# A change to a kernel

A Trainium2 kernel in Tile. Each change is traced through the code before it is run; then its result is given, and at the end why.

## The inputs

From the reference program:

~~~python
D_MODEL = 1024
BATCH = 1
SEQ = 1024
DEPTH = 1
CTX_LEN = 256
GRID_W = 64
D_MIX = 1024
HEAD_DIM = 64
N_Q_HEADS = 8
N_KV_HEADS = 2
Q_PER_KV = N_Q_HEADS // N_KV_HEADS
D_ATTN = N_Q_HEADS * HEAD_DIM
D_KV = N_KV_HEADS * HEAD_DIM
N_GM_GROUPS = 8
GM_GROUP_DIM = 64
D_GM = N_GM_GROUPS * GM_GROUP_DIM
CHUNK = 128
Q_BLOCK = 128
D_IN = D_ATTN + 2 * D_KV + 2 * D_GM
ROPE_THETA = 10000.0
N_EXPERTS = 16
CAPACITY_FACTOR = 2
EXPERT_FF = 2048
EPS = 1e-6
kernel_name = "hybrid_gqa_gmlp_ecmoe_dit_layer"
_drawn_inputs = setup_inputs
def setup_inputs(seed: int = 0) -> dict:
    key = jax.random.key(seed)
    ks = jax.random.split(key, 21)
    f32 = jnp.float32
    L = DEPTH
    def nrm(k, shape, s):
        return jax.random.normal(k, shape, f32) * s
    return {
        "x": nrm(ks[0], (BATCH, SEQ, D_MODEL), 1.0),
        "c": nrm(ks[1], (BATCH, D_MODEL), 1.0),
        "ctx": nrm(ks[2], (BATCH, CTX_LEN, D_MODEL), 1.0),
        "c_ctx": nrm(ks[3], (D_MODEL,), 1.0),
        "w_mod": nrm(ks[4], (L, D_MODEL, 6 * D_MODEL), D_MODEL ** -0.5),
        "b_mod": nrm(ks[5], (L, 6 * D_MODEL), 0.02),
        "g_mix": 1.0 + nrm(ks[6], (L, D_MODEL), 0.02),
        "g_ffn": 1.0 + nrm(ks[7], (L, D_MODEL), 0.02),
        "w_in": nrm(ks[8], (L, D_MODEL, D_IN), D_MODEL ** -0.5),
        "q_gain": 1.0 + nrm(ks[9], (L, HEAD_DIM), 0.02),
        "k_gain": 1.0 + nrm(ks[10], (L, HEAD_DIM), 0.02),
        "v_gain": 1.0 + nrm(ks[11], (L, D_GM), 0.02),
        "w_s": nrm(ks[12], (L, N_GM_GROUPS, CHUNK, CHUNK), CHUNK ** -0.5),
        "b_s": 1.0 + nrm(ks[13], (L, N_GM_GROUPS, CHUNK), 0.02),
        "w_out": nrm(ks[14], (L, D_MIX, D_MODEL), D_MIX ** -0.5),
        "w_router": nrm(ks[15], (L, D_MODEL, N_EXPERTS), D_MODEL ** -0.5),
        "w1": nrm(ks[16], (L, N_EXPERTS, D_MODEL, EXPERT_FF), D_MODEL ** -0.5),
        "w3": nrm(ks[17], (L, N_EXPERTS, D_MODEL, EXPERT_FF), D_MODEL ** -0.5),
        "w2": nrm(ks[18], (L, N_EXPERTS, EXPERT_FF, D_MODEL), EXPERT_FF ** -0.5),
        "g_final": 1.0 + nrm(ks[19], (D_MODEL,), 0.02),
    }
def setup_inputs(seed=0):
    import zlib
    import numpy as np
    out = dict(_drawn_inputs(seed))
    spreads = {}
    factors = {'ctx': 4.481,
     'g_mix': 2.947,
     'g_ffn': 2.778,
     'q_gain': 8.0,
     'k_gain': 8.0,
     'v_gain': 4.111,
     'b_s': 3.405,
     'g_final': 2.832}
    for name, (base, spread) in spreads.items():
        noise = np.random.default_rng([zlib.crc32(name.encode()), seed]).standard_normal(out[name].shape)
        drawn = base * np.exp(spread * noise) if base else spread * noise
        out[name] = __import__('jax').numpy.asarray(drawn.astype(out[name].dtype))
    for name, factor in factors.items():
        out[name] = (out[name] * factor).astype(out[name].dtype)
    return out
~~~

## The kernel

This version passes the check below. Parts that the changes do not touch are left out, as marked.

~~~python
from contextlib import ExitStack
from itertools import chain
import concourse.bass as bass
import concourse.tile as tile
from concourse import mybir
from concourse._compat import with_exitstack
F32 = mybir.dt.float32
F32R = mybir.dt.float32r
BF = mybir.dt.bfloat16
I32 = mybir.dt.int32
AF = mybir.ActivationFunctionType
OP = mybir.AluOpType
AX = mybir.AxisListType
PSUM = bass.MemoryType.PSUM
P = 128
D = 1024
S = 1024
CTX = 256
NT = S // P
NC = CTX // P
NK = NT + NC
DJ = D // P
HD = 64
NQ = 8
NKV = 2
QPK = NQ // NKV
NE = 16
CAP = 128
FF = 2048
EPS = 1e-6
BIG = 4096.0
def rows(ap, r0, nr, c0, nc_):
    w = ap.shape[-1]
    return bass.AP(tensor=ap.tensor, offset=ap.offset + r0 * w + c0,
                   ap=[[w, P], [P * w, nr // P], [1, nc_]])
def bcast(ap, n):
    return bass.AP(tensor=ap.tensor, offset=ap.offset, ap=[[0, P], [1, n]])
@with_exitstack
def layer(ctx: ExitStack, tc: tile.TileContext, a, out, dbg=None):
    nc = tc.nc
    dbg = dbg or {}
    def pool(name, bufs=1, side=None, **kw):
        return tc.alloc_tile_pool(name=name, bufs=bufs, side=side, reuse_waits="tile", **kw)
# ... lines 44 to 48 left out
    def w_pair():
        return [[whl.tile([P, 2, 512], F32R, name=n) for n in ("whi", "wlo")] for _ in range(2)]
    def w_part(pair, jj):
        return [w[:, jj % 2, :] for w in pair[jj // 2]]
    ident = consts.tile([P, P], F32, name="ident")
# ... lines 54 to 56 left out
    sel4 = consts.tile([4, 2], F32, name="sel4")
    nc.vector.tensor_add(sel4, ident[:4, 0:2], ident[:4, 2:4])
    mhalf = consts.tile([P, 20], F32, name="mhalf")
    nc.vector.memset(mhalf, -0.5)
    junk = consts.tile([P, 1], F32, name="junk")
    onec = consts.tile([P, 1], F32, name="onec")
    nc.vector.memset(onec, 1.0)
    def rsqrt_mean(dst, ss, n, w):
        nc.vector.tensor_scalar(dst, ss, 1.0 / n, EPS, op0=OP.mult, op1=OP.add)
        nc.gpsimd.tensor_tensor(dst, dst, mhalf[:, :w], op=OP.pow)
    NV = 32 + 48 + 8
    colv = consts.tile([P, NV], F32, name="colv")
    csil = consts.tile([P, DJ, 2], F32, name="csil")
    c4 = consts.tile([P, DJ, 4], F32R, name="c4")
    modc = consts.tile([P, 16, 2], F32, name="modc")
    modl = consts.tile([P, 32], F32, name="modl")
    B1, B2 = modc[:, 0:8, :], modl[:, 8:16]
    G1 = consts.tile([P, DJ, 2], F32, name="G1")
    G2 = consts.tile([P, DJ], F32, name="G2")
    wr = consts.tile([P, DJ, NE], F32, name="wr")
    brow = consts.tile([P, NE], F32, name="brow")
    affs = consts.tile([P, NT, NE], F32, name="affs")
    gate = consts.tile([P, NE], F32, name="gate")
    idx = consts.tile([P, NE], I32, name="idx")
    mixp = pool("mixp")
    HA = [mixp.tile([P, 2, DJ, P], F32R, name=f"H{i}") for i in range(2)]
    gms = pool("gms")
    def gm_tile(dt):
        return gms.tile([P, 4096], dt, name="gm")
    kvp = pool("kvp")
    K1 = kvp.tile([P, NKV, NK * P], F32R, name="K1")
    V = kvp.tile([P, NK * NKV, HD], F32, name="V")
    cosG, sinG = (kvp.tile([P, NT, 2, 32], F32, name=n) for n in ("cosG", "sinG"))
    QD = [kvp.tile([P, NQ, 2, HD], F32, name="qd")]
    pa = pool("pa", 1)
    HL = [kvp.tile([P, 4, DJ, P], F32R, name="HL0")]
    def h1_tiles(dt):
        return [kvp.tile([P, 4, DJ, P], dt, name=n) for n in ("HL1", "HH1")]
    def h_part(w, t):
        return (HA[t // 2][:, t % 2] if t < 4 else HH1[:, t - 4]) if w == 0 else HL[t // 4][:, t % 4]
# ... lines 97 to 100 left out
    vecs = xs.tile([NV, P], F32, name="vecs")
# ... lines 102 to 104 left out
    pv = psA.tile([P, 512], F32, name="tp", bufs=3)
# ... lines 106 to 109 left out
    def split_to(hi, lo, src, eng=None):
        nc.scalar.copy(hi, src)
        (eng or nc.vector).tensor_tensor(lo, src, hi.bitcast(F32), op=OP.subtract)
    XS = {}
    gm4 = gm_tile(F32)
    def x_load(kt):
        XS[kt] = gm4[:, (kt - 4) * D:(kt - 3) * D] if 4 <= kt < 8 else xs.tile(
            [P, D], F32, name="x", bufs=4)
        nc.sync.dma_start(XS[kt], a["x"][kt * P:(kt + 1) * P, :] if kt < NT else
                          a["ctx"][(kt - NT) * P:(kt - NT + 1) * P, :])
    def x_prep(kt):
        x = XS[kt]
        jk = xs.tile([P, D], BF, name="jk")
        r = xs.tile([P, 1], F32, name="r", bufs=3)
        nc.scalar.activation(jk, x, AF.Square, accum_out=r)
        rsqrt_mean(r, r, D, 1)
        yield
        nc.vector.tensor_scalar(x, x, r, None, op0=OP.mult)
        yield
    def x_steps(kts):
        gs = [x_prep(kt) for kt in kts]
        next(gs[0])
        for g, g2 in zip(gs, gs[1:] + [iter(())]):
            next(g2, None)
            yield
            next(g)
            yield
    def modulate(g, n, j):
        i = 1 if g == 2 else 0
        pt = psA.tile([P, 512], F32, name="tp", bufs=3)[:, :n * P]
        for t in range(n):
            nc.tensor.transpose(pt[:, t * P:(t + 1) * P], XS[g * 4 + t][:, j * P:(j + 1) * P], ident)
        h = xs.tile([P, 512], F32, name="h", bufs=2)[:, :n * P]
# ... lines 143 to 149 left out
    def kv_group(g, side, steps):
        n = 2 if g == 2 else 4
        ps = [psA.tile([P, 512], F32, name="pj", bufs=4) for _ in range(n)]
        modulate(g, n, 0)
        modulate(g, n, 1)
        for j in range(DJ):
            if j + 2 < DJ:
                modulate(g, n, j + 2)
            for t in range(n):
# ... lines 159 to 162 left out
                nc.tensor.matmul(ps[t][:, :256], hl, wkv[j // 4][0][:, j % 4, :], start=False, stop=(j == DJ - 1))
            for _ in range(steps):
                next(side, None)
        for t in range(n):
            kt = g * 4 + t
            nc.scalar.copy(kraw[:, kt], ps[t][:, :128].rearrange("p (g d) -> p g d", g=NKV))
            nc.scalar.copy(V[:, kt * NKV:(kt + 1) * NKV], ps[t][:, 128:256].rearrange("p (g d) -> p g d", g=NKV))
    pm1 = psA.tile([P, 512], F32, name="pk", bufs=1)[:, :32].rearrange("p (b i) -> p b i", i=2)
    wraw = [rawp.tile([P, 4, 512], F32, name="raw") for _ in range(2)]
# ... lines 172 to 174 left out
    wraw += [rawp.tile([P, 4, 512], F32, name="raw") for _ in range(2)]
    CB = (2, 3, 0, 1)
    def mod_load(n):
        nc.sync.dma_start(wraw[n], rows(a["w_mod"], n % 2 * 512, 512, CB[n // 2] * 512, 512))
    def mod_rows(n):
        jh = n % 2
        if jh == 0:
            XS["pr"] = psA.tile([P, 512], F32, name="pj", bufs=4)
# ... lines 183 to 191 left out
    def mod_columns(n, pr):
        mr = xs.tile([P, 512], F32, name="h", bufs=2)[:4]
        nc.vector.tensor_copy(mr, pr[:4, :])
        for b in range(4):
            nc.tensor.matmul(pm1[:, CB[n] * 4 + b, :], mr[:, b * P:(b + 1) * P], sel4, start=True, stop=True)
# ... lines 197 to 208 left out
    for n in range(8):
        mod_rows(n)
        if n == 2:
            pv = psA.tile([P, 512], F32, name="tp", bufs=3)
# ... lines 213 to 240 left out
    wraw = [rawp.tile([P, 4, 512], F32, name="raw") for _ in range(2)]
# ... lines 242 to 244 left out
    def w_steps():
        for jh in range(2):
            for jj in range(4):
                split_to(*w_part(wb[jh], jj), wraw[jh][:, jj, :], nc.gpsimd)
                yield
    wkv = [[w.rearrange("p a b -> p (a b)").rearrange("p (j c) -> p j c", j=4) for w in h] for h in wkv]
    cosT, sinT = (pa.tile([P, NT, 32], F32, name=n) for n in ("cosT", "sinT"))
    qgb = pa.tile([P, 2, 32], F32, name="qgb")
    kgb = pa.tile([P, HD], F32, name="kgb")
    vgb = pa.tile([P, 512], F32, name="vgb")
    wsT = pa.tile([P, 8, P], F32, name="wsT")
    kraw = pa.tile([P, NK, NKV, HD], F32, name="kraw")
# ... lines 257 to 264 left out
    HHC = gmc[:, 0]
# ... lines 266 to 273 left out
    wsr = pq_.tile([P, 8, P], F32, name="kr")
    nc.sync.dma_start(wsr, a["w_s"].rearrange("g i j -> i g j"))
    NS = 3 * NT
    C0 = (768 + 512, 768, 0)
    plan = {}
    def at(s, k, f, *args):
        plan.setdefault((s, k), []).append((f, args))
    wst = [wb, [None, None], [None, None]]
    wrest = rawp.tile([P, 4, 512], F32, name="raw")
    def w_load(n, jh, jj):
        r0 = jh * 512 + jj * P
        nc.sync.dma_start(wrest[:, jj, :], a["w_in"][r0:r0 + P, C0[n]:C0[n] + 512])
    def w_split(n, jh, jj):
        if jj == 0:
            wst[n][jh] = w_pair()
        split_to(*w_part(wst[n][jh], jj), wrest[:, jj, :], nc.vector if jh and jj % 2 == 0 else nc.gpsimd)
# ... lines 290 to 296 left out
    wg = rawp.tile([P, 4, 512], F32, name="raw")
    gs = {}
    def g_load(n):
        if n < 64:
            cb, j = divmod(n, DJ)
            nc.sync.dma_start(wg[:, n % 4, :], a["w_mod"][j * P:(j + 1) * P, 2048 + cb * 512:2560 + cb * 512])
    def g_unit(n):
        cb, j = divmod(n, DJ)
        if n < 64:
            if j == 0:
                gs[cb] = pq_.tile([P, 512], F32, name="g", bufs=2)
# ... lines 308 to 312 left out
        if j == 2 and cb:
            gs["pm"] = psA.tile([P, 512], F32, name="pk", bufs=1)
# ... lines 315 to 330 left out
    def k_norm(step):
        kv = kraw.rearrange("p t g d -> p (t g) d")
        if step == 0:
            ks["big"] = pq_.tile([P, NK, NKV, HD], F32, name="big")
            ks["ss"] = pq_.tile([P, NK * NKV], F32, name="kss")
            nc.scalar.activation(ks["big"], kraw, AF.Square)
        big, ss = ks["big"], ks["ss"]
        if step == 1:
            nc.vector.tensor_reduce(out=ss, in_=big.rearrange("p t g d -> p (t g) d"), axis=AX.X, op=OP.add)
            rsqrt_mean(ss, ss, HD, NK * NKV)
        if step == 2:
            nc.vector.tensor_tensor(kv, kv, ss.unsqueeze(2).to_broadcast([P, NK * NKV, HD]), op=OP.mult)
        if step == 3:
            nc.vector.tensor_tensor(kv, kv, kgb[:, None, :].to_broadcast([P, NK * NKV, HD]), op=OP.mult)
        if step == 4:
            ks["kr"] = pq_.tile([P, NT, NKV * 2, 32], F32, name="kr")
# ... lines 347 to 359 left out
    def k_pair(t2, step):
        if step == 0:
            kd = ks["kd"] = pq_.tile([P, 2, NKV, 2, HD], F32, name="vp")
# ... lines 363 to 366 left out
        if step == 1:
            pk = psA.tile([P, 512], F32, name="tp", bufs=3)
# ... lines 369 to 374 left out
        if step == 2:
            nc.scalar.copy(kc, ks["pk"])
        if step == 3:
            nc.vector.tensor_sub(kc[HD:], ks["pk"][HD:], kc[HD:].bitcast(F32))
# ... lines 379 to 383 left out
    def ws_transposed():
        for h in range(2):
            pw = psA.tile([P, 512], F32, name="tp", bufs=3)
            for g in range(4):
                nc.tensor.transpose(pw[:, g * P:(g + 1) * P], wsr[:, h * 4 + g, :], ident)
            nc.scalar.copy(wsT[:, h * 4:h * 4 + 4, :], pw.rearrange("p (g i) -> p g i", g=4))
    at(0, 7, ws_transposed)
    ps = {}
    vst = {}
    def v_norm(t):
        vg = vst[t] = pq_.tile([P, 512], F32, name="vv", bufs=2)
        nc.scalar.activation(vg, ps[t], AF.Gelu)
        sq = pq_.tile([P, 512], BF, name="jk")
        r = vst["r", t] = pq_.tile([P, 1], F32, name="r", bufs=2)
        nc.scalar.activation(sq, vg, AF.Square, accum_out=r)
        rsqrt_mean(r, r, 512, 1)
    def v_gain(t):
        if t % 2 == 0:
            vst["vp"] = pq_.tile([P, 8, 2, 64], F32, name="vp")
        nc.vector.scalar_tensor_tensor(vst["vp"][:, :, t % 2, :], vst[t].rearrange("p (g d) -> p g d", g=8),
                                       vst["r", t], vgb.rearrange("p (g d) -> p g d", g=8), op0=OP.mult, op1=OP.mult)
    def v_mix(t, hf):
        pm = vst["pm", hf] = psA.tile([P, 512], F32, name="tp", bufs=3).rearrange("p (g s d) -> p g s d", g=4, s=2)
        for gg in range(4):
            nc.tensor.matmul(pm[:, gg], wsT[:, hf * 4 + gg, :], vst["vp"][:, hf * 4 + gg], start=True, stop=True)
    def v_bias(t, hf):
        for s_ in range(2):
            nc.vector.tensor_tensor(
                gmall[t + s_].rearrange("p (g d) -> p g d", g=8)[:, hf * 4:hf * 4 + 4, :], vst["pm", hf][:, :, s_, :],
                bsc[:, hf * 4:hf * 4 + 4].unsqueeze(2).to_broadcast([P, 4, 64]), op=OP.add)
# ... lines 414 to 422 left out
    def u_gate(s):
        u = pq_.tile([P, 512], F32, name="vv", bufs=2)
        nc.scalar.activation(u, ps[s], AF.Gelu)
        nc.gpsimd.tensor_tensor(gmall[s - NT], gmall[s - NT], u, op=OP.mult)
# ... lines 427 to 429 left out
    def q_tables():
        g = qgb[:, None].to_broadcast([P, NT, 2, 32])
        nc.gpsimd.tensor_tensor(cosG, cosT.unsqueeze(2).to_broadcast([P, NT, 2, 32]), g, op=OP.mult)
        nc.gpsimd.tensor_tensor(sinG, sinT.unsqueeze(2).to_broadcast([P, NT, 2, 32]), g, op=OP.mult)
    at(14, 7, q_tables)
    qst = {}
    def q_norm(t):
        if t == 0:
            qst["tmp"] = pq_.tile([P, NK, NKV, HD], F32, name="big").rearrange("p t g d -> p (t g d)")
        sq = qst["tmp"][:, :512]
        nc.scalar.activation(sq, ps[2 * NT + t], AF.Square)
        ss = qst["ss", t] = kvp.tile([P, NQ], F32, name="ss", bufs=2)
        nc.vector.tensor_reduce(out=ss, in_=sq.rearrange("p (h d) -> p h d", h=NQ), axis=AX.X, op=OP.add)
        rsqrt_mean(ss, ss, HD, NQ)
    def q_gain(t):
        if t < NT - 1:
            qn = pq_.tile([P, NQ, HD], F32, name="vv", bufs=2)
        else:
            qn = pb_.tile([P, 512], F32, name="pf", bufs=4).rearrange("p (h d) -> p h d", h=NQ)
# ... lines 449 to 457 left out
    def q_rotate(t):
        qn = qst[t]
        xv = qn.rearrange("p h (s i) -> p h s i", s=2)
        if t % 4 == 0:
            w = mixp.tile([P, 2048], F32, name=f"H{t // 4}")
            qall.extend(w[:, i * 512:(i + 1) * 512] for i in range(4))
        dv = qall[t].rearrange("p (h s i) -> p h s i", h=NQ, s=2)
        ts = qst["tmp"][:, 512:1024] if t < NT - 1 else pb_.tile([P, 512], F32, name="pf", bufs=4)
# ... lines 466 to 478 left out
    def small_loads():
        nc.sync.dma_start(qgb.rearrange("p s i -> p (s i)"), bcast(a["q_gain"], HD))
        nc.sync.dma_start(wr, a["w_router"].rearrange("(j p) e -> p j e", p=P))
# ... lines 482 to 484 left out
    QAB = [[hflat[0][:, 2560:3072], hflat[0][:, 3072:3584]], [hflat[0][:, 3584:], hflat[1][:, 3584:]]]
    VH, VL = (hflat[i][:, :(1 + 2 * NK * NKV) * HD] for i in (1, 2))
    def k_second(g):
        nc.scalar.copy(K2[:HD, g], K1[:HD, g])
    def k_ones():
        nc.gpsimd.memset(K2[HD:].bitcast(F32), 1.0 / HD)
    def exp_table():
        nc.scalar.activation(junk, onec, AF.Exp)
    def v_ones():
        for w, val in ((VH, 1.0), (VL, 0.0)):
            w = w.rearrange("p (b d) -> p b d", d=HD)
            nc.gpsimd.memset(w[:, ::2, :].bitcast(F32), val)
    def v_split():
        hi, lo = (w.rearrange("p (b d) -> p b d", d=HD)[:, 1::2, :] for w in (VH, VL))
        split_to(hi, lo, V)
# ... lines 500 to 505 left out
    HORD = (0, 2, 1, 3)
    U = {}
    def head(u, psum, tags):
        ptile = lambda k: psum.tile([P, 512], F32, name=tags[k][0], bufs=tags[k][1])
# ... lines 510 to 520 left out
        QA, QB = QAB[0][u % 2], QAB[1][u % 2]
        nc.scalar.copy(QA, pq)
        nc.vector.tensor_sub(QB[:HD], pq[:HD], QA[:HD].bitcast(F32))
        yield
        mx = kvp.tile([P, QPK, 3], F32, name="mx", bufs=2)
# ... lines 526 to 542 left out
        m4 = kvp.tile([P, QPK], F32, name="m4", bufs=2)
# ... lines 544 to 546 left out
        for h in range(QPK):
            nc.tensor.transpose(pmx[:, h * P:(h + 1) * P], m4[:, h:h + 1].to_broadcast([P, P]), ident)
            yield
        nc.scalar.copy(QB[HD:], pmx[HD:])
        U[u] = (QA, QB)
    h0 = head(0, psA, (("tp", 3), ("tp", 3)))
    def head0(n):
        for _ in range(n):
            next(h0, None)
    for sk in ((18, 6), (19, 2), (19, 3), (19, 4), (19, 5), (20, 0)) + tuple(
            (s, k) for s in (20, 21, 22) for k in (2, 4, 6, 7)) + ((23, 0), (23, 3), (23, 4), (23, 5), (23, 6), (23, 6)):
        at(*sk, head0, 1)
    for s in range(NS):
        n, t = divmod(s, NT)
        p = ps[s] = psA.tile([P, 512], F32, name="pj", bufs=4)
        hh, hl = h_part(0, t), h_part(1, t)
        for j in range(DJ):
# ... lines 564 to 566 left out
            nc.tensor.matmul(p, hl[:, j, :], hi, start=False, stop=(j == DJ - 1))
            for f, args in plan.pop((s, j), ()):
                f(*args)
    for sk in sorted(plan):
        for f, args in plan[sk]:
            f(*args)
    for _ in h0:
        pass
# ... lines 575 to 579 left out
    psA.release()
    def dump(name, tl):
        if name in dbg:
            nc.gpsimd.dma_start(dbg[name], tl)
    psB = pool("psB", 1, space=PSUM)
    gtp = pool("gtp", side="right")
    gt1b = pb_.tile([P, D], F32, name="gt1b")
    gt2b = gtp.tile([P, D], F32, name="gt2b")
    def gates():
        nc.vector.scalar_tensor_tensor(G2, modl[:, 16:24], 1.0, gffnc, op0=OP.add, op1=OP.mult)
        pr = psB.tile([P, 512], F32, name="tp", bufs=2)
# ... lines 591 to 596 left out
        for c0, dst in ((0, gt1b), (24, gt2b)):
            for hf in range(2):
                pb = psB.tile([P, 512], F32, name="tp", bufs=2)
                for jj in range(4):
                    j = c0 + hf * 4 + jj
                    nc.tensor.transpose(pb[:, jj * P:(jj + 1) * P], modl[:, j:j + 1].to_broadcast([P, P]), ident)
                nc.scalar.copy(dst[:, hf * 512:(hf + 1) * 512], pb)
                yield
    def scores(u, kt):
        QA, QB = U[u]
        g = u % NKV
        pst = psB.tile([P, 512], F32, name="st", bufs=2)
        nc.tensor.matmul(pst, K1[:, g, kt * P:(kt + 1) * P], QA, start=True, stop=False)
        nc.tensor.matmul(pst, K2[:, g, kt * P:(kt + 1) * P], QB, start=False, stop=True)
        pf = pb_.tile([P, 512], F32, name="pf", bufs=4)
        nc.scalar.activation(pf, pst, AF.Exp, scale=HD ** -0.5)
        ph = pb_.tile([P, 512], F32R, name="ph", bufs=LAG + 1)
        if kt % 2 or kt == 4 or (u == 0 and kt == 0):
            nc.scalar.copy(ph, pf)
        else:
            nc.vector.tensor_copy(ph, pf)
        pl = pb_.tile([P, 512], F32R, name="pl", bufs=LAG + 1)
        (nc.vector if kt in PL_DVE else nc.gpsimd).tensor_tensor(pl, pf, ph.bitcast(F32), op=OP.subtract)
        return ph, pl
    def values(u, k, ph, pl):
        t, g = divmod(u, NKV)
        if k == 0:
            U["po", u] = psB.tile([P, 512], F32, name="po", bufs=2)
        po = U["po", u]
        b = (k * NKV + g) * 2 * HD
        for o, blk in enumerate((slice(b + HD, b + 3 * HD), slice(b, b + 2 * HD))):
            sl = slice(o * 256, (o + 1) * 256)
            for n, (st, mv) in enumerate(((VH, ph), (VL, ph), (VH, pl))):
                nc.tensor.matmul(po[:, sl], st[:, blk], mv[:, sl], start=(k == 0 and o == 0 and n == 0),
                                 stop=(k == NK - 1 and n == 2), skip_group_check=True)
        if k == NK - 1:
            del U["po", u], U[u]
            rec = pb_.tile([P, 256], F32, name="rec", bufs=1)
            nc.scalar.copy(rec[:HD], po[HD:, 0:256])
            nc.scalar.copy(rec[HD:], po[:HD, 256:512])
            U["rec"] = nc.vector.reciprocal(rec, rec)
            dst = qall[t][:, g * 256:(g + 1) * 256]
# ... lines 639 to 641 left out
    def w_out(cb, jh, later=None):
        raw = rawp.tile([P, 4, 512], F32, name="raw")
# ... lines 644 to 656 left out
    NU = NT * NKV
    LAG = 4
    PL_DVE = (2, 6)
# ... lines 660 to 690 left out
    w4 = [raw4.tile([P, 4, 512], F32R, name="raw") for _ in range(2)]
# ... lines 692 to 694 left out
    upper = pc_.tile([P, P], BF, name="upper")
# ... lines 696 to 698 left out
    ones_bf = pc_.tile([P, P], BF, name="ones_bf")
    nc.vector.memset(ones_bf, 1.0)
    slots = rt.tile([P, CAP], F32, name="slots")
    nc.gpsimd.iota(slots, pattern=[[1, CAP]], base=-int(BIG), channel_multiplier=0,
                   allow_small_or_imprecise_dtypes=True)
    info = rt.tile([P, NT, NE, 5], BF, name="info")
    pos = rt.tile([P, NT, NE], F32, name="pos")
    for t in range(NT):
        nc.vector.memset(info[:, t, :, 0:1], float(t))
    pio = pc_.tile([P, 1], F32, name="pio")
    nc.gpsimd.iota(pio, pattern=[[0, 1]], base=0, channel_multiplier=1, allow_small_or_imprecise_dtypes=True)
    nc.vector.tensor_copy(info[:, :, :, 1], pio[:, :, None].to_broadcast([P, NT, NE]))
    def cleaners(x, n):
        d = n // 2
        while d:
            y = pc_.tile([NE, CAP], F32, name="bit", bufs=4)
            xv, yv = (v.rearrange("e (b s d) -> e b s d", s=2, d=d) for v in (x, y))
            nc.vector.tensor_tensor(yv[:, :, 0, :], xv[:, :, 0, :], xv[:, :, 1, :], op=OP.max)
            nc.vector.tensor_tensor(yv[:, :, 1, :], xv[:, :, 0, :], xv[:, :, 1, :], op=OP.min)
            x = y
            d //= 2
            yield
        return x
    TOP = {}
    def sort_chunk(t, src):
        h = CAP // 2
        l = pc_.tile([NE, CAP], F32, name="l", bufs=2)
        for i in range(h // 8):
# ... lines 727 to 729 left out
            if i < h // 8 - 1:
                for k in range(2):
                    sk = src[:, k * h:(k + 1) * h]
                    nc.vector.match_replace(out=sk, in_to_replace=m8[k], in_values=sk, imm_value=-1.0)
            yield
        x = pc_.tile([NE, CAP], F32, name="bit", bufs=4)
# ... lines 736 to 739 left out
        if 0 < t < NT - 1:
            y = pc_.tile([NE, CAP], F32, name="bit", bufs=4)
# ... lines 742 to 744 left out
        if t < NT - 1:
            y = pc_.tile([NE, CAP], F32, name="top", bufs=2)
# ... lines 747 to 750 left out
    def c_load(t):
        xr = pc_.tile([P, D], F32, name="xr", bufs=3)
        nc.sync.dma_start(xr, a["x"][t * P:(t + 1) * P, :])
        mh = pc_.tile([P, DJ, P], F32R, name="mh", bufs=2)
        ml = pc_.tile([P, DJ, P], F32R, name="ml", bufs=2)
        split_to(mh[:, :4, :], ml[:, :4, :], qall[t].rearrange("p (j t) -> p j t", j=4), nc.gpsimd)
        pt = psC.tile([P, 512], F32, name="tp", bufs=2)
        for jj in range(4):
            nc.tensor.transpose(pt[:, jj * P:(jj + 1) * P], gmall[t][:, jj * P:(jj + 1) * P], ident)
        split_to(mh[:, 4:, :], ml[:, 4:, :], pt.rearrange("p (j t) -> p j t", j=4))
        return xr, mh, ml
    def c_proj(ps, mh, ml, cb, js):
        for j in js:
            hi, lo = w_part(wob[cb][j // 4], j % 4)
            nc.tensor.matmul(ps, mh[:, j, :], hi, start=(j == 0), stop=False)
            nc.tensor.matmul(ps, mh[:, j, :], lo, start=False, stop=False)
            nc.tensor.matmul(ps, ml[:, j, :], hi, start=False, stop=(j == DJ - 1))
    def c_half(t, cb, ps, xr, sq):
        sl = slice(cb * 512, (cb + 1) * 512)
        nc.vector.tensor_add(xr[:, sl], ps, xr[:, sl])
        jk = pc_.tile([P, 512], BF, name="jk", bufs=1)
# ... lines 772 to 777 left out
        nc.scalar.dma_start(acc[t * P:(t + 1) * P, :], xr)
        xn = pc_.tile([P, D], F32, name="xn", bufs=2)
        (nc.vector if t == NT - 1 else nc.gpsimd).tensor_scalar(xn, xr, sq[:, 2:3], None, op0=OP.mult)
        nc.scalar.dma_start(xn2d[t * P:(t + 1) * P, :], xn)
    def c_logits(hf, xr, pl):
        pt = psC.tile([P, 512], F32, name="tp", bufs=2)
        for jj in range(4):
            nc.tensor.transpose(pt[:, jj * P:(jj + 1) * P], xr[:, (hf * 4 + jj) * P:(hf * 4 + jj + 1) * P], ident)
        xT = pc_.tile([P, 4, P], F32, name="xT", bufs=2)
        (nc.vector if hf else nc.scalar).__getattribute__("tensor_copy" if hf else "copy")(
            xT, pt.rearrange("p (j t) -> p j t", j=4))
        for jj in range(4):
            j = hf * 4 + jj
            nc.tensor.matmul(pl[:, :NE], xT[:, jj, :], wr[:, j, :], start=(j == 0), stop=(j == DJ - 1))
    def c_soft(t, pl, r, dst):
        lg = pc_.tile([P, NE], F32, name="lg", bufs=2)
        st = pc_.tile([P, 4], F32, name="stt", bufs=2)
        nc.vector.scalar_tensor_tensor(lg, pl[:, :NE], r, brow, op0=OP.mult, op1=OP.add)
        nc.vector.tensor_reduce(out=st[:, 0:1], in_=lg, axis=AX.X, op=OP.max, negate=True)
        nc.scalar.activation(lg, lg, AF.Exp, bias=st[:, 0:1], accum_out=st[:, 1:2])
        TOP["st"] = st[:, 1:2]
        nc.vector.reciprocal(st[:, 2:3], st[:, 1:2])
        nc.vector.tensor_scalar(affs[:, t, :], lg, st[:, 2:3], None, op0=OP.mult)
        pT = psC.tile([P, 512], F32, name="pr", bufs=3)
        nc.tensor.transpose(pT[:NE, :P], affs[:, t, :], ident)
        nc.vector.tensor_copy(dst, pT[:NE, :P])
    ld, run = {0: c_load(0)}, iter(())
    back = None
    for t in range(NT + 1):
        if t < NT:
            xr, mh, ml = ld.pop(t)
            ps = psC.tile([P, 512], F32, name="pj", bufs=3)
            c_proj(ps, mh, ml, 0, range(DJ))
        if back is not None:
            tb, xb, pb, sqb = back
            c_logits(1, xb, pb)
            dst = pc_.tile([NE, CAP], F32, name="adst", bufs=2)
            c_soft(tb, pb, sqb[:, 2:3], dst)
            run = chain(run, sort_chunk(tb, dst))
        if t < NT:
            sq = pc_.tile([P, 4], F32, name="sq", bufs=3)
            c_half(t, 0, ps, xr, sq)
            ps = psC.tile([P, 512], F32, name="pj", bufs=3)
            c_proj(ps, mh, ml, 1, range(4))
            pl = psC.tile([P, 512], F32, name="pr", bufs=3)
            c_logits(0, xr, pl)
            c_proj(ps, mh, ml, 1, range(4, DJ))
            if t + 1 < NT:
                ld[t + 1] = c_load(t + 1)
            c_half(t, 1, ps, xr, sq)
            back = (t, xr, pl, sq)
        for _ in range(21):
            next(run, None)
    for _ in run:
        pass
    S3, F = TOP["x"], TOP["f"]
    def parts(dst3, src):
        t1 = pc_.tile([P, NT, NE], F32, name="pos2")
        nc.vector.tensor_copy(dst3[:, :, :, 2], src)
        nc.vector.tensor_sub(t1, src, dst3[:, :, :, 2])
        nc.vector.tensor_copy(dst3[:, :, :, 3], t1)
        nc.vector.tensor_sub(t1, t1, dst3[:, :, :, 3])
        nc.vector.tensor_copy(dst3[:, :, :, 4], t1)
    parts(info, affs)
    mm = pc_.tile([NE, CAP + 1], F32, name="mm")
    nc.vector.tensor_tensor(mm[:, :CAP - 1], S3[:, :CAP - 1], F[:, CAP - 2::-1], op=OP.min)
    nc.vector.tensor_copy(mm[:, CAP - 1:CAP], S3[:, CAP - 1:])
    nc.vector.tensor_copy(mm[:, CAP:], F[:, CAP - 1:])
    vstar = pc_.tile([NE, 1], F32, name="vstar")
    nc.vector.tensor_reduce(out=vstar, in_=mm, axis=AX.X, op=OP.max)
    pth = psC.tile([P, 512], F32, name="pr", bufs=3)
    nc.tensor.transpose(pth[:, 0:NE], vstar.to_broadcast([NE, P]), ident[:NE, :NE])
    ge = pc_.tile([P, NT, 2, NE], BF, name="ge")
    vb = pth[:, None, :NE].to_broadcast([P, NT, NE])
    nc.vector.tensor_tensor(ge[:, :, 0, :], affs, vb, op=OP.is_gt)
    nc.vector.tensor_tensor(ge[:, :, 1, :], affs, vb, op=OP.is_equal)
    pp_ = psC.tile([P, 512], F32, name="pr", bufs=3)
    pn = psC.tile([P, 512], F32, name="pr", bufs=3)
    ppv = pp_[:, :NT * 2 * NE].rearrange("p (t a e) -> p t (a e)", t=NT, a=2)
    gev = ge.rearrange("p t a e -> p t (a e)")
    nc.tensor.matmul(ppv, upper, gev, start=True, stop=False, skip_group_check=True)
    for c in range(NT - 1):
        nc.tensor.matmul(ppv[:, c + 1:, :], ones_bf, gev[:, c:c + 1, :].to_broadcast([P, NT - 1 - c, 2 * NE]),
                         start=False, stop=(c == NT - 2), skip_group_check=True)
    for c in range(NT):
        nc.tensor.matmul(pn[:, :NE], ones_bf, gev[:, c, :NE], start=(c == 0), stop=(c == NT - 1))
    above = pc_.tile([P, 1, NE], F32, name="above")
    nc.vector.tensor_copy(above[:, 0, :], pn[:, :NE])
    pos2 = pc_.tile([P, NT, NE], F32, name="pos2")
    nc.vector.scalar_tensor_tensor(pos, ppv[:, :, :NE], -BIG, ge[:, :, 0, :], op0=OP.add, op1=OP.mult)
    nc.vector.tensor_tensor(pos2, ppv[:, :, NE:], above.to_broadcast([P, NT, NE]), op=OP.add)
    nc.vector.scalar_tensor_tensor(pos2, pos2, -BIG, ge[:, :, 1, :], op0=OP.add, op1=OP.mult)
    nc.vector.tensor_add(pos, pos, pos2)
    dump("aff", affs)
    psC.release()
    pc_.release()
    gms.release()
    mixp.release()
    psD = pool("psD", 1, space=PSUM)
    raw3 = pool("raw3", 4)
    raw5 = pool("raw5", 3)
    pd = pool("pd", 1)
    mD = tc.manual_schedule()
    mD.__enter__()
    FIRST = (rawp, rawp, raw2, raw2, raw2, raw3, raw3, raw3, raw3, raw4, raw4)
    TURN = (rawp, rawp, raw2, raw5, raw5, raw5, raw2, raw2, raw3, raw3, raw3, raw3, raw4, raw4)
    NQT = NE * 4
    sel = rt.tile([P, NE, 5], F32, name="sel")
    BLK, HALF = [], []
    for i in range(NQT + 1):
        if i < NQT:
            e, q = divmod(i, 4)
            for w in ("w1", "w3"):
                for jh in range(2):
                    HALF += [(len(BLK), hf, i, w, jh * 2 + hf) for hf in range(2)]
                    BLK.append(rows(a[w][e], jh * 512, 512, q * 512, 512))
        if i:
            e, q = divmod(i - 1, 4)
            for fh in range(2):
                HALF += [(len(BLK), hf, i, "w2", fh * 2 + hf) for hf in range(2)]
                BLK.append(rows(a["w2"][e], q * 512 + fh * 256, 256, 0, D))
    NB = len(BLK)
    BLK += [rows(acc, k * 256, 256, 0, D) for k in range(NT // 2)]
    raws, pairs, after = {}, {}, {}
    place = lambda n: FIRST[n] if n < len(FIRST) else TURN[(n - len(FIRST)) % len(TURN)]
    users = {}
    for n in range(len(BLK)):
        us = users.setdefault(place(n).name, [])
        size = {rawp.name: 2, raw4.name: 2, raw3.name: 4}.get(place(n).name, 3)
        after[us[-size] if len(us) >= size else None, n] = 0
        us.append(n)
    after = {k: [n for p, n in after if p == k] for k, _ in after}
    def load(n, gate=None):
        if n < len(BLK):
            raws[n] = place(n).tile([P, 4, 512], F32, name="raw")
            src = BLK[n]
            if gate is not None:
                gate(raws[n][:, 0, 0:1], 0.0)
            nc.sync.dma_start(raws[n] if src.shape[1] == 4 else raws[n].rearrange("p a b -> p (a b)").rearrange(
                "p (j c) -> p j c", j=2), src)
    def split(m, eng=None):
        if m < len(HALF):
            n, hf = HALF[m][:2]
            pairs[m] = [whl.tile([P, 2, 512], F32R, name=nm) for nm in ("whi", "wlo")]
            if eng is None:
                split_to(*pairs[m], raws[n][:, hf * 2:hf * 2 + 2, :])
            else:
                for j in range(2):
                    split_to(*(w[:, j, :] for w in pairs[m]), raws[n][:, hf * 2 + j, :], eng)
            if hf:
                del raws[n]
                for k in after.get(n, ()):
                    load(k)
    for n in after[None]:
        if n < len(FIRST):
            load(n)
    nc.scalar.activation(junk, TOP["st"], AF.Silu)
    with tc.issue_after(TOP["pow"].ins):
        for m in range(6):
            split(m, nc.gpsimd)
    def choose(e):
        px = psD.tile([P, 512], F32, name="tp", bufs=2)
        oh = rt.tile([P, NT, CAP], BF, name="oh", bufs=1)
        nc.vector.tensor_tensor(oh, slots[:, None, :].to_broadcast([P, NT, CAP]),
                                pos[:, :, e:e + 1].to_broadcast([P, NT, CAP]), op=OP.is_equal)
        for c in range(NT):
            nc.tensor.matmul(px[:, :5], oh[:, c, :], info[:, c, e, :], start=(c == 0), stop=(c == NT - 1))
        nc.vector.tensor_copy(sel[:, e, :], px[:, :5])
        nc.vector.scalar_tensor_tensor(idx[:, e:e + 1], sel[:, e, 0:1], float(P), sel[:, e, 1:2], op0=OP.mult, op1=OP.add)
        nc.vector.tensor_add(gate[:, e:e + 1], sel[:, e, 2:3], sel[:, e, 3:4])
        nc.vector.tensor_add(gate[:, e:e + 1], gate[:, e:e + 1], sel[:, e, 4:5])
    XE, G = {}, {}
    def gather(e):
        G["xe"] = pd.tile([P, D], F32, name="xe", bufs=1)
        nc.gpsimd.indirect_dma_start(out=G["xe"], out_offset=None, in_=xn2d,
                                     in_offset=bass.IndirectOffsetOnAxis(ap=idx[:, e:e + 1], axis=0))
    def x_turn(e, hf):
        if hf == 0:
            XE[e] = [pd.tile([P, DJ, P], F32R, name=n, bufs=2) for n in ("xh", "xl")]
        G["pt", hf] = psD.tile([P, 512], F32, name="tp", bufs=2)
        for jj in range(4):
            nc.tensor.transpose(G["pt", hf][:, jj * P:(jj + 1) * P],
                                G["xe"][:, (hf * 4 + jj) * P:(hf * 4 + jj + 1) * P], ident)
    def x_scale(hf):
        xf = G["xf", hf] = pd.tile([P, 4, P], F32, name="xf", bufs=2)
        for jj in range(4):
            j, p = hf * 4 + jj, G["pt", hf][:, jj * P:(jj + 1) * P]
            if hf:
                nc.vector.tensor_scalar(xf[:, jj, :], p, G2[:, j:j + 1], B2[:, j:j + 1], op0=OP.mult, op1=OP.add)
            else:
                nc.scalar.activation(xf[:, jj, :], p, AF.Identity, scale=G2[:, j:j + 1], bias=B2[:, j:j + 1])
    def x_split(e, hf):
        hs = slice(hf * 4, hf * 4 + 4)
        split_to(XE[e][0][:, hs, :], XE[e][1][:, hs, :], G["xf", hf])
    def silu(i):
        s = G["s"] = pd.tile([P, 512], F32, name="s", bufs=1)
        nc.scalar.activation(s, PS[i][0], AF.Silu)
    def hidden(i):
        nc.vector.tensor_mul(G["s"], G["s"], PS[i][1])
    def h_turn(i):
        G["ph"] = psD.tile([P, 512], F32, name="tp", bufs=2)
        for k in range(4):
            nc.tensor.transpose(G["ph"][:, k * P:(k + 1) * P], G["s"][:, k * P:(k + 1) * P], ident)
    def h_high():
        G["th"], G["tl"] = (pd.tile([P, 4, P], F32R, name=n, bufs=1) for n in ("th", "tl"))
        nc.scalar.copy(G["th"], G["ph"].rearrange("p (j t) -> p j t", j=4))
    def h_low():
        nc.vector.tensor_sub(G["tl"], G["ph"].rearrange("p (j t) -> p j t", j=4), G["th"].bitcast(F32))
    def y_scale(e, cb):
        if cb == 0:
            G["ye"] = pd.tile([P, D], F32, name="ye", bufs=1)
        sl = slice(cb * 512, (cb + 1) * 512)
        nc.vector.scalar_tensor_tensor(G["ye"][:, sl], PY[e][cb], gate[:, e:e + 1], gt2b[:, sl], op0=OP.mult, op1=OP.mult)
    def y_add(e):
        nc.gpsimd.indirect_dma_start(out=acc, out_offset=bass.IndirectOffsetOnAxis(ap=idx[:, e:e + 1], axis=0),
                                     in_=G["ye"], in_offset=None, compute_op=OP.add)
    def last_rows():
        G["gf"] = pd.tile([P, D], F32, name="xe", bufs=1)
        nc.gpsimd.dma_start(G["gf"], bcast(a["g_final"], D))
        io = pd.tile([P, D], F32, name="xl", bufs=2)
        nc.gpsimd.iota(io, pattern=[[1, D]], base=0, channel_multiplier=0, allow_small_or_imprecise_dtypes=True)
        row = pd.tile([P, 1], F32, name="row", bufs=1)
        s15 = sel[:, NE - 1, :]
        nc.vector.scalar_tensor_tensor(row, s15[:, 0:1], float(P), s15[:, 1:2], op0=OP.mult, op1=OP.add)
        G["oh"] = pd.tile([P, NT, P], F32R, name="xh", bufs=2)
        nc.vector.tensor_scalar(G["oh"].rearrange("p t c -> p (t c)"), io, row, None, op0=OP.is_equal)
    plan = {}
    PS, PY = {}, {}
    at(NQT - 3, 4, last_rows)
    for i in range(NQT):
        at(i, 5, silu, i)
        at(i, 9, hidden, i)
        at(i, 11, h_turn, i)
        at(*((i + 1, 0) if i < NQT - 1 else (i, 11)), h_high)
        at(*((i + 1, 2) if i < NQT - 1 else (i, 11)), h_low)
    for e in range(NE):
        if e < NE - 1:
            at(4 * e + 5, 0, y_scale, e, 0)
            at(4 * e + 5, 1, y_scale, e, 1)
            at(4 * e + 5, 1, y_add, e)
        if e:
            at(e - 1, 5, choose, e)
            at(4 * e - 3 if e == 1 else 4 * e - 4, 0, gather, e)
            for hf in range(2):
                at(4 * e - 1, 0 + hf, x_turn, e, hf)
                at(4 * e - 1, 2 + hf, x_scale, hf)
                at(4 * e - 1, 4 + hf, x_split, e, hf)
    choose(0)
    gather(0)
    for n in after[None]:
        if n >= len(FIRST):
            load(n, nc.gpsimd.memset)
    for f in (lambda hf: x_turn(0, hf)), x_scale, (lambda hf: x_split(0, hf)):
        for hf in range(2):
            f(hf)
    LA = 4
    k, now = 0, 0
    for h, (n, hf, i, w, part) in enumerate(HALF):
        if i != now:
            for k in range(k, 12):
                for f, args in plan.pop((now, k), ()):
                    f(*args)
            k, now = 0, i
        if h + LA >= 6:
            split(h + LA)
        pr = pairs.pop(h)
        if w == "w2":
            e, q = divmod(i - 1, 4)
            if q == 0 and part == 0:
                PY[e] = [psD.tile([P, 512], F32, name=f"py{c}", bufs=1) for c in range(2)]
            hi, lo = (x.rearrange("p a b -> p (a b)") for x in pr)
            th, tl = G["th"][:, part, :], G["tl"][:, part, :]
            fst, lst = q == 0 and part == 0, q == 3 and part == 3
            for cb in range(2):
                sl = slice(cb * 512, (cb + 1) * 512)
                nc.tensor.matmul(PY[e][cb], th, hi[:, sl], start=fst, stop=False)
                nc.tensor.matmul(PY[e][cb], th, lo[:, sl], start=False, stop=False)
                nc.tensor.matmul(PY[e][cb], tl, hi[:, sl], start=False, stop=lst)
        else:
            if w == "w1" and part == 0:
                PS[i] = [psD.tile([P, 512], F32, name=f"p{c}", bufs=2) for c in (1, 3)]
            p = PS[i][w == "w3"]
            xh, xl = XE[i // 4]
            for jj in range(2):
                j = part * 2 + jj
                hi, lo = (x[:, jj, :] for x in pr)
                nc.tensor.matmul(p, xh[:, j, :], hi, start=(j == 0), stop=False)
                nc.tensor.matmul(p, xh[:, j, :], lo, start=False, stop=False)
                nc.tensor.matmul(p, xl[:, j, :], hi, start=False, stop=(j == DJ - 1))
        for f, args in plan.pop((i, k), ()):
            f(*args)
        k += 1
    yp = [whl.tile([P, 2, 512], F32R, name=nm) for nm in ("whi", "wlo")]
    for cb in range(2):
        y_scale(NE - 1, cb)
        split_to(*(w[:, cb, :] for w in yp), G["ye"][:, cb * 512:(cb + 1) * 512])
    zs, rs = {}, {}
    def z_add(t):
        z = zs[t] = raws[NB + t // 2].rearrange("p a b -> p (a b)")[:, t % 2 * D:(t % 2 + 1) * D]
        for cb in range(2):
            pz = psD.tile([P, 512], F32, name=("p1", "p3")[cb], bufs=2)
            for w in range(2):
                nc.tensor.matmul(pz, G["oh"][:, t, :], yp[w][:, cb, :], start=(w == 0), stop=(w == 1))
            zc = z[:, cb * 512:(cb + 1) * 512]
            nc.vector.tensor_tensor(zc, pz, zc, op=OP.add)
        jk = pd.tile([P, D], BF, name="s", bufs=1)
        rs[t] = pd.tile([P, 1], F32, name="r", bufs=3)
        nc.scalar.activation(jk, z, AF.Square, accum_out=rs[t])
    def z_norm(t):
        z, r = zs[t], rs[t]
        if t % 2 and t < NT - 1:
            nc.scalar.activation(z, z, AF.Copy, scale=r)
            nc.gpsimd.tensor_tensor(z, z, G["gf"], op=OP.mult)
        else:
            nc.vector.scalar_tensor_tensor(z, z, r, G["gf"], op0=OP.mult, op1=OP.mult)
        nc.sync.dma_start(out[t * P:(t + 1) * P, :], z)
    for t in range(NT + 1):
        if t < NT:
            z_add(t)
            rsqrt_mean(rs[t], rs[t], D, 1)
        if t:
            z_norm(t - 1)
    mD.__exit__(None, None, None)
    pd.release()
    for p in (raw5, raw3, psD, rt, raw4, raw2, gtp, whl, rawp, consts):
        p.release()
_INS = {"x": (S, D), "c": (D,), "ctx": (CTX, D), "c_ctx": (D,), "w_mod": (D, 6 * D), "b_mod": (6 * D,),
        "g_mix": (D,), "g_ffn": (D,), "w_in": (D, 1792), "q_gain": (HD,), "k_gain": (HD,), "v_gain": (512,),
        "w_s": (8, P, P), "b_s": (8 * P,), "w_out": (D, D), "w_router": (D, NE), "w1": (NE, D, FF),
        "w3": (NE, D, FF), "w2": (NE, FF, D), "g_final": (D,)}
def _tables(np):
    inv = np.float32(10000.0) ** (-np.arange(16, dtype=np.float32) / np.float32(16))
    n = np.arange(S)
    ang = np.concatenate([(n // 64).astype(np.float32)[:, None] * inv,
                          (n % 64).astype(np.float32)[:, None] * inv], axis=1).astype(np.float32)
    lay = lambda t: np.ascontiguousarray(t.astype(np.float32).reshape(NT, P, 32).transpose(1, 0, 2))
    return {"cos_t": lay(np.cos(ang)), "sin_t": lay(np.sin(ang))}
def kernel(**inputs):
    import numpy as _np
    import concourse.bacc as _bacc
    from concourse.bass_utils import run_bass_kernel_spmd as _run
    nc = _bacc.Bacc("TRN2", target_bir_lowering=False, num_devices=1)
    host = {n: _np.ascontiguousarray(inputs[n]).reshape(s) for n, s in _INS.items()}
    host.update(_tables(_np))
    arrays, aps = {}, {}
    for name, v in host.items():
        arrays[f"in_{name}_dram"] = v
        aps[name] = nc.dram_tensor(f"in_{name}_dram", v.shape, mybir.dt.from_np(v.dtype), kind="ExternalInput").ap()
    out = nc.dram_tensor("out_0_dram", (S, D), F32, kind="ExternalOutput").ap()
    with tile.TileContext(nc) as tc:
        layer(tc, aps, out)
    r = _run(nc, [arrays], core_ids=[0])
    return r.results[0]["out_0_dram"].reshape(1, S, D)
~~~

## The check

Each version is built for the chip and then run in the instruction-level simulator with its race detector on. The run must end, and the outputs must be finite and agree with the reference within bounds. A version can fail by a data race, a semaphore race, a deadlock, NaN or inf, wrong values, a read of memory that it has not written, or a refusal by the build. The simulator fills memory that was never written with NaN and refuses most reads of bytes that still belong to an earlier tile. Tile gives a tile its slot at its first write; tiles of one tag take their slots in the order in which the code first writes them, while other ready work may be reordered; a deadlock over slots is found when the kernel is built.

## Change 1, to the kernel above

~~~diff
--- before.py
+++ after.py
@@ -978,11 +978,12 @@
         G["ph"] = psD.tile([P, 512], F32, name="tp", bufs=2)
         for k in range(4):
             nc.tensor.transpose(G["ph"][:, k * P:(k + 1) * P], G["s"][:, k * P:(k + 1) * P], ident)
-    def h_high():
-        G["th"], G["tl"] = (pd.tile([P, 4, P], F32R, name=n, bufs=1) for n in ("th", "tl"))
-        nc.scalar.copy(G["th"], G["ph"].rearrange("p (j t) -> p j t", j=4))
-    def h_low():
-        nc.vector.tensor_sub(G["tl"], G["ph"].rearrange("p (j t) -> p j t", j=4), G["th"].bitcast(F32))
+    def h_high(i):
+        G["th", i], G["tl", i] = (pd.tile([P, 4, P], F32R, name=n, bufs=b) for n, b in (
+            (("th", 1), ("tl", 1)) if i < NQT - 1 else (("xf", 2), ("xf", 2))))
+        nc.scalar.copy(G["th", i], G["ph"].rearrange("p (j t) -> p j t", j=4))
+    def h_low(i):
+        nc.vector.tensor_sub(G["tl", i], G["ph"].rearrange("p (j t) -> p j t", j=4), G["th", i].bitcast(F32))
     def y_scale(e, cb):
         if cb == 0:
             G["ye"] = pd.tile([P, D], F32, name="ye", bufs=1)
@@ -1006,10 +1007,9 @@
     at(NQT - 3, 4, last_rows)
     for i in range(NQT):
         at(i, 5, silu, i)
-        at(i, 9, hidden, i)
-        at(i, 11, h_turn, i)
-        at(*((i + 1, 0) if i < NQT - 1 else (i, 11)), h_high)
-        at(*((i + 1, 2) if i < NQT - 1 else (i, 11)), h_low)
+        steps = ((i, 9), (i, 11), (i + 1, 0), (i + 1, 2)) if i < NQT - 1 else ((i, 7), (i, 9), (i, 9), (i, 11))
+        for sk, f in zip(steps, (hidden, h_turn, h_high, h_low)):
+            at(*sk, f, i)
     for e in range(NE):
         if e < NE - 1:
             at(4 * e + 5, 0, y_scale, e, 0)
@@ -1046,7 +1046,7 @@
             if q == 0 and part == 0:
                 PY[e] = [psD.tile([P, 512], F32, name=f"py{c}", bufs=1) for c in range(2)]
             hi, lo = (x.rearrange("p a b -> p (a b)") for x in pr)
-            th, tl = G["th"][:, part, :], G["tl"][:, part, :]
+            th, tl = (G[n, i - 1][:, part, :] for n in ("th", "tl"))
             fst, lst = q == 0 and part == 0, q == 3 and part == 3
             for cb in range(2):
                 sl = slice(cb * 512, (cb + 1) * 512)
@@ -1091,12 +1091,13 @@
         else:
             nc.vector.scalar_tensor_tensor(z, z, r, G["gf"], op0=OP.mult, op1=OP.mult)
         nc.sync.dma_start(out[t * P:(t + 1) * P, :], z)
-    for t in range(NT + 1):
+    for t in range(NT + 2):
         if t < NT:
             z_add(t)
-            rsqrt_mean(rs[t], rs[t], D, 1)
-        if t:
-            z_norm(t - 1)
+        if 0 < t <= NT:
+            rsqrt_mean(rs[t - 1], rs[t - 1], D, 1)
+        if t > 1:
+            z_norm(t - 2)
     mD.__exit__(None, None, None)
     pd.release()
     for p in (raw5, raw3, psD, rt, raw4, raw2, gtp, whl, rawp, consts):
~~~

### Trace

1. Hunks in order.
 - Hunk 1: `h_high` and `h_low` take `i`. `G["th"]` and `G["tl"]` become `G["th", i]` and `G["tl", i]`. For i = 63 both tiles come from tag "xf" of `pd` (bufs 2) instead of "th" and "tl" (bufs 1).
 - Hunk 2: for i < 63 the four steps stay at (i,9), (i,11), (i+1,0), (i+1,2). For i = 63 they move to (63,7), (63,9), (63,9), (63,11). Buffers touched: `G["s"]`, the th and tl tiles, PSUM tags "p3" and "tp".
 - Hunk 3: the w2 matmuls read `G[n, i - 1]`.
 - Hunk 4: the tail runs `range(NT + 2)`, with `rsqrt_mean` one turn behind `z_add` and `z_norm` two behind. Tag "r" (bufs 3) and the z tiles live longer.

2. Name lookups. Is every key written before its read? The w2 halves of turn i read `G["th", i-1]`. For i = 1, the reads come at k = 8..11, after the eight w1/w3 halves; `h_high(0)` was run at (1,0) and `h_low(0)` at (1,2). Turn 32 is alike with i-1 = 31. Turn 63 reads key 62, set at (63,0) and filled at (63,0) and (63,2). Turn 64 reads key 63, set at (63,9). Tuple keys already in G are ("pt", hf) and ("xf", hf), which do not collide. In the generator `for n in ("th", "tl")`, `n` is local to the generator, so the `n` unpacked from HALF is untouched. `th` and `tl` are unpacked at once, so `i` and `part` have their present values. No other printed line uses the bare keys.

3. Are the plan entries all reached? Turn 0 has eight halves, k = 0..7; at the change to turn 1, `for k in range(k, 12)` flushes (0,8)..(0,11), so `hidden(0)` at 9 and `h_turn(0)` at 11 run. Turn 63 has twelve halves: w1 at k = 0..3, w3 at 4..7, w2 of 62 at 8..11. `plan.pop((i, k), ())` follows the matmuls of each k, so (63,7), (63,9) and (63,11) are all popped in turn 63. Turn 64 has four halves and nothing from these steps planned for it.

4. Is PS[63][1] complete when `hidden(63)` reads it at k = 7? The last w3 matmul has part = 3, jj = 1, j = 7, with `stop=(j == DJ - 1)`, and lies at k = 7. The pop comes after those matmuls, so `nc.vector.tensor_mul(G["s"], G["s"], PS[i][1])` is traced after the group closes. `silu(63)` at k = 5 reads PS[63][0], whose group closed at k = 3, and writes `G["s"]` two positions before `hidden`. The multiply has one PSUM input and one SBUF input, as the Trainium skill's PSUM page allows for VectorE.

5. At (63,9) two entries share a slot of the plan. `at` appends, and zip gives `h_turn` before `h_high`, so the transposes write `G["ph"]` before `nc.scalar.copy(G["th", i], ...)` reads it. Is the previous `G["ph"]` still wanted? `h_low(62)` ran at (63,2), before `h_turn(63)` rebinds the name. `h_low(63)` at (63,11) sees the ph of 63, since no other h_turn follows. "tp" has two slots. The previous "tp" tile is that of `h_turn(62)` at (62,11), whose last reader is `h_low(62)`; a free slot therefore never depends on later code.

6. The "xf" tiles. The older tiles of that tag are those of `x_scale` for e = 15, at (59,2) and (59,3), last read by `x_split` at (59,4) and (59,5). No e = 16 exists, and `last_rows` takes "xe", "xl", "row" and "xh". So in turn 63 both slots are free for reuse: th of 63 at k = 9, tl of 63 at k = 11. Two live tiles, two slots. The shape is [P, 4, P] at 4 bytes, 2048 bytes per partition in both uses, so the tag does not grow. The dtype changes from F32 to F32R in one tag; `io` and the F32R xl tile share "xl" in the same manner, and slots are sized by bytes.
 Does ScalarE or VectorE write the tiles legally? Copy PSUM to SBUF F32R, and subtract PSUM minus SBUF into SBUF F32R: the operand kinds are those for i < 63.

7. Why separate tiles matter: could `h_high(63)` overwrite operands still in use? The matmuls at k = 10 and 11 of turn 63 still read key 62. Those sit in "th" and "tl"; key 63 sits in "xf". With one-slot tags the early copy would have needed a slot held by later matmuls, but the branch `if i < NQT - 1 else (("xf", 2), ("xf", 2))` avoids that. For i = 62, `h_high` at (63,0) reuses the slot of key 61, whose last matmul is at (62,11). That closes.

8. Engine cycles in turn 63. At k = 7, `split(h + LA)` precedes the matmuls, so VectorE has finished issuing the split for k = 11 before `hidden`, which waits for matmuls of k = 7. Those need the pair of k = 7, split four halves before. At k = 9, PE transposes wait for `hidden`, which needs only PE work up to k = 7. ScalarE's copy at k = 9 waits for the transposes. PE's matmuls of k = 10 and 11 need pairs already split at the starts of k = 6 and 7. `h_low` at k = 11 waits for the copy. The splits for later halves, up to the end of HALF, wait for pairs consumed earlier on PE and for loads issued earlier; each wait points backward in traced order. The whl slot count is in left-out lines, but the order of splits and pair reads is unchanged. No cycle appears.

9. First matmul reader of key 63: turn 64, k = 0, part 0. th was written at (63,9), all four blocks; tl at (63,11), all four blocks. The writers precede the reads in the code, and Tile orders them by tile.
 `PY[15]` closes at part 3 as before. `G["s"]` is last read by the transposes at (63,9), and the tail's `jk` under tag "s" comes afterwards.

10. Tail by hand. t = 0: `z_add(0)`. t = 1: `z_add(1)`, rsqrt of rs[0]. t = 2: `z_add(2)`, rsqrt of rs[1], `z_norm(0)`. t = 3: rs[3] needs a fourth tile; rs[0] was last read by `z_norm(0)` in trip 2, so its slot is released by earlier code, while rs[1] and rs[2] keep theirs. Three live tiles match `bufs=3`. t = 7: rs[4] was last read in trip 6. t = 8: no `z_add`, rsqrt of rs[7], `z_norm(6)`. t = 9: `0 < t <= NT` is false, `z_norm(7)`. Every rs is scaled once and every row block stored once; each rsqrt precedes its norm.
 Does the longer life of z harm anything? z is a view of `raws[NB + t // 2]`, and no block is loaded after those four, so its slots are not taken again. PSUM "p1" and "p3" are released by the vector add within `z_add`, unaffected.

11. Does the delay of `rsqrt_mean` pass a raw sum to a scale? `z_norm(t - 2)` in trip t uses rs[t-2], treated in trip t-1. For z_norm(1), the ScalarE copy reads rs[1], which GpSimd's pow wrote in trip 2; the dependency crosses engines and Tile draws it.

12. Weighing. The arithmetic is unchanged; only positions and slots move. The riskiest new access is the early `h_high(63)` while key 62 is still being multiplied, closed by the "xf" branch with its two idle slots. Next is the third live rs tile, closed by `bufs=3`. The left-out lines bear on neither. The forecast is that the version passes.

Verdict before the run: it passes the check (chance of passing: 91 in 100).

### Result

The version passed the check.

## Why change 1 passed

A near version read memory that it had not written, or went out of bounds:

~~~text
RuntimeError: Attempt to read data for sbuf tensor tl_17277 (id: 3243) accessed memory that's potentially conflicting with
  - tl_17175 (line 982, id: 3222)
~~~

From that version to this one:

~~~diff
--- before.py
+++ after.py
@@ -979,9 +979,10 @@
         for k in range(4):
             nc.tensor.transpose(G["ph"][:, k * P:(k + 1) * P], G["s"][:, k * P:(k + 1) * P], ident)
-    def h_high():
-        G["th"], G["tl"] = (pd.tile([P, 4, P], F32R, name=n, bufs=1) for n in ("th", "tl"))
-        nc.scalar.copy(G["th"], G["ph"].rearrange("p (j t) -> p j t", j=4))
-    def h_low():
-        nc.vector.tensor_sub(G["tl"], G["ph"].rearrange("p (j t) -> p j t", j=4), G["th"].bitcast(F32))
+    def h_high(i):
+        G["th", i], G["tl", i] = (pd.tile([P, 4, P], F32R, name=n, bufs=b) for n, b in (
+            (("th", 1), ("tl", 1)) if i < NQT - 1 else (("xf", 2), ("xf", 2))))
+        nc.scalar.copy(G["th", i], G["ph"].rearrange("p (j t) -> p j t", j=4))
+    def h_low(i):
+        nc.vector.tensor_sub(G["tl", i], G["ph"].rearrange("p (j t) -> p j t", j=4), G["th", i].bitcast(F32))
     def y_scale(e, cb):
         if cb == 0:
@@ -1008,6 +1009,6 @@
         at(i, 5, silu, i)
         steps = ((i, 9), (i, 11), (i + 1, 0), (i + 1, 2)) if i < NQT - 1 else ((i, 7), (i, 9), (i, 9), (i, 11))
-        for sk, f, args in zip(steps, (hidden, h_turn, h_high, h_low), ((i,), (i,), (), ())):
-            at(*sk, f, *args)
+        for sk, f in zip(steps, (hidden, h_turn, h_high, h_low)):
+            at(*sk, f, i)
     for e in range(NE):
         if e < NE - 1:
@@ -1046,5 +1047,5 @@
                 PY[e] = [psD.tile([P, 512], F32, name=f"py{c}", bufs=1) for c in range(2)]
             hi, lo = (x.rearrange("p a b -> p (a b)") for x in pr)
-            th, tl = G["th"][:, part, :], G["tl"][:, part, :]
+            th, tl = (G[n, i - 1][:, part, :] for n in ("th", "tl"))
             fst, lst = q == 0 and part == 0, q == 3 and part == 3
             for cb in range(2):
~~~

The riskiest place is turn 63, where `h_high` for i = 63 now runs at (63,9), while the w2 matmuls of i - 1 = 62 still run at k = 10 and 11. Popped work follows the matmuls of its k.

In the near version `h_high` rebinds the shared `G["th"], G["tl"]` there, and `h_low` is planned at (63,11). From k = 10, `th, tl = G["th"][:, part, :], G["tl"][:, part, :]` therefore names the new tiles. The th tile is already 63's data, and the tl tile has no write yet. The message shows exactly that read: `tl_17277` conflicting with `tl_17175` of the same one-slot tag. That the reader is the k = 10 matmul is likely; the message names the tiles but not the instruction.

The passing version keys the tiles, `G["th", i]`, and reads `G[n, i - 1]`, so k = 10 and 11 still name 62's tiles. Key 63 takes both slots of "xf", whose last earlier tiles were read by `x_split` at (59,4) and (59,5). Keys alone with `bufs=1` would make the copy wait for matmuls traced later; that variant was not run.

The deciding rule comes from the code (a Python name is looked up when the matmul is traced) and from the message (a tile must be written before it is read).

On a chip. No chip run of this version is shown, and a pass in the simulator leaves that open.

The trace in hindsight. Steps 2 and 7 decided it: step 2 shows turn 63 reads key 62, and step 7 shows that "xf" frees the early copy from the "th" slot. Step 7 weighs only the slot, not the rebinding of one shared name, which is what broke the near version; step 2's keyed lookup closes that all the same. Step 8 leaves the whl slot count to left-out lines and argues from the unchanged split order. The pass settles that no deadlock arises in turn 63 and that three live rs tiles suffice.

To carry over. When a step that allocates a tile and rebinds a shared name is moved earlier, list every later read through that name and check which tile it then names and whether that tile is written. Then check that the new tile's slot does not wait on those reads.
